# A change to a kernel

A Trainium2 kernel in Tile for eight cores. Each change is traced through the code before it is run; then its result is given, and at the end why.

## The inputs

From the reference program:

~~~python
D_MODEL = 2048
BATCH = 1
SEQ = 256
DEPTH = 1
N_META = 16
HEAD_DIM = 64
RWKV_HEADS = 16
RWKV_WIDTH = RWKV_HEADS * HEAD_DIM
FOX_HEADS = 16
FOX_WIDTH = FOX_HEADS * HEAD_DIM
DECAY_LORA = 96
AAA_LORA = 96
GATE_LORA = 256
D_FF = -(-8 * D_MODEL // (3 * 256)) * 256
Q_BLOCK = 128
RMS_EPS = 1e-6
GN_EPS = 64e-5
ATTN_SCALE = HEAD_DIM ** -0.5
RWKV_SPLITS = (RWKV_WIDTH, 2 * RWKV_WIDTH, 3 * RWKV_WIDTH,
               3 * RWKV_WIDTH + DECAY_LORA, 3 * RWKV_WIDTH + DECAY_LORA + AAA_LORA)
RWKV_COLS = 3 * RWKV_WIDTH + DECAY_LORA + AAA_LORA + GATE_LORA
FOX_SPLITS = (FOX_WIDTH, 2 * FOX_WIDTH, 3 * FOX_WIDTH)
FOX_COLS = 3 * FOX_WIDTH + FOX_HEADS
N_IN = RWKV_COLS + FOX_COLS + 2 * D_MODEL
kernel_name = 'hybrid_rwkv7_fox_meta_gated_block'
F32 = jnp.float32
_drawn_inputs = setup_float32
def setup_float32(seed: int = 0) -> dict:
    key = jax.random.key(0)
    ks = jax.random.split(key, 24)
    nrm = lambda k, shape, scale: jax.random.normal(k, shape, F32) * scale
    Dp = DEPTH
    return {
        'x': nrm(ks[0], (BATCH, SEQ, D_MODEL), 1.0),
        'meta_tokens': nrm(ks[1], (N_META, D_MODEL), 1.0),
        'norm1_g': 1.0 + nrm(ks[2], (Dp, D_MODEL), 0.05),
        'w_in': nrm(ks[3], (Dp, D_MODEL, N_IN), D_MODEL ** -0.5),
        'rwkv_mu': jax.random.uniform(ks[4], (Dp, RWKV_COLS), F32, 0.0, 1.0),
        'rwkv_w0': jax.random.uniform(ks[5], (Dp, RWKV_WIDTH), F32, -5.0, -1.0),
        'rwkv_w2': nrm(ks[6], (Dp, DECAY_LORA, RWKV_WIDTH), 0.5 * DECAY_LORA ** -0.5),
        'rwkv_a0': nrm(ks[7], (Dp, RWKV_WIDTH), 0.1),
        'rwkv_a2': nrm(ks[8], (Dp, AAA_LORA, RWKV_WIDTH), 0.5 * AAA_LORA ** -0.5),
        'rwkv_g2': nrm(ks[9], (Dp, GATE_LORA, RWKV_WIDTH), GATE_LORA ** -0.5),
        'rwkv_k_k': 0.85 + nrm(ks[10], (Dp, RWKV_WIDTH), 0.05),
        'rwkv_k_a': 1.0 + nrm(ks[11], (Dp, RWKV_WIDTH), 0.05),
        'rwkv_r_k': nrm(ks[12], (Dp, RWKV_HEADS, HEAD_DIM), 0.1),
        'rwkv_gn_w': 1.0 + nrm(ks[13], (Dp, RWKV_WIDTH), 0.05),
        'rwkv_gn_b': nrm(ks[14], (Dp, RWKV_WIDTH), 0.01),
        'fox_q_norm_g': 1.0 + nrm(ks[15], (Dp, HEAD_DIM), 0.05),
        'fox_k_norm_g': 1.0 + nrm(ks[16], (Dp, HEAD_DIM), 0.05),
        'fox_f_bias': jax.random.uniform(ks[17], (Dp, FOX_HEADS), F32, 1.0, 4.0),
        'w_branch_a': nrm(ks[18], (Dp, RWKV_WIDTH, D_MODEL), RWKV_WIDTH ** -0.5),
        'w_branch_b': nrm(ks[19], (Dp, FOX_WIDTH, D_MODEL), FOX_WIDTH ** -0.5),
        'w_o': nrm(ks[20], (Dp, D_MODEL, D_MODEL), D_MODEL ** -0.5),
        'norm2_g': 1.0 + nrm(ks[21], (Dp, D_MODEL), 0.05),
        'w_gate_up': nrm(ks[22], (Dp, D_MODEL, 2 * D_FF), D_MODEL ** -0.5),
        'w_down': nrm(ks[23], (Dp, D_FF, D_MODEL), D_FF ** -0.5),
    }
def setup_float32(seed=0):
    import zlib
    import numpy as np
    out = dict(_drawn_inputs(seed))
    spreads = {}
    factors = {'rwkv_w2': 6.449,
     'rwkv_a0': 4.238,
     'rwkv_k_k': 21.54,
     'rwkv_k_a': 3.464,
     'rwkv_gn_w': 3.502,
     'rwkv_gn_b': 28.693,
     'fox_q_norm_g': 7.979,
     'fox_k_norm_g': 5.95}
    for name, (base, spread) in spreads.items():
        noise = np.random.default_rng([zlib.crc32(name.encode()), seed]).standard_normal(out[name].shape)
        drawn = base * np.exp(spread * noise) if base else spread * noise
        out[name] = __import__('jax').numpy.asarray(drawn.astype(out[name].dtype))
    for name, factor in factors.items():
        out[name] = (out[name] * factor).astype(out[name].dtype)
    return out
def setup_inputs():
    return {k: jnp.asarray(v).astype(jnp.bfloat16) for k, v in setup_float32(0).items()}
~~~

## The kernel

This version passes the check below. Parts that the changes do not touch are left out, as marked.

~~~python
import ml_dtypes
import numpy as np
import concourse.bass as bass
from concourse import mybir
BF = mybir.dt.bfloat16
HF = mybir.dt.float16
F32 = mybir.dt.float32
ACT = mybir.ActivationFunctionType
ALU = mybir.AluOpType
AX = mybir.AxisListType
GROUPS = [list(range(8))]
ALL = ("core_a", "core_b", "hbm")
D = 2048
L = 272
KD = 16
DFF = 5632
FH = 704
C_R, C_K, C_V, C_LORA = 0, 1024, 2048, 3072
C_FQ, C_FK, C_FV, C_F, C_G = 3520, 4544, 5568, 6592, 6608
EXPC = float(np.exp(-0.5)) * 0.5
SEG = [(0, 16, 0), (16, 128, 17), (144, 128, 146)]
def input_shard_spec():
    return {
        "rwkv_w0": (None, ALL), "rwkv_w2": (None, None, ALL), "rwkv_a0": (None, ALL),
        "rwkv_a2": (None, None, ALL), "rwkv_g2": (None, None, ALL), "rwkv_k_k": (None, ALL),
        "rwkv_k_a": (None, ALL), "rwkv_r_k": (None, ALL, None), "rwkv_gn_w": (None, ALL),
        "rwkv_gn_b": (None, ALL), "w_branch_a": (None, None, ALL), "w_branch_b": (None, None, ALL),
        "w_o": (None, None, ALL), "norm2_g": (None, ALL), "w_down": (None, None, ALL),
        "x": (None, ALL, None),
    }
# ... lines 31 to 45 left out
def kernel(tc, ins, outs):
# ... lines 47 to 57 left out
    with ExitStack() as es:
# ... lines 59 to 64 left out
        def T(name, shape, dt=BF):
            return sb.tile(shape, dt, name=name)
        TP = T
        def PZ(shape=(128, 272), dt=F32):
            return psz.tile(list(shape), dt, name="z")
        def PW(shape=(128, 512), dt=F32):
            return psw.tile(list(shape), dt, name="w")
        def PM(shape=(128, 512), dt=F32):
            return psm.tile(list(shape), dt, name="m")
        def PT(shape=(128, 512), dt=F32):
            return pst.tile(list(shape), dt, name="t")
        mm = nc.tensor.matmul
        V, A, G = nc.vector, nc.scalar, nc.gpsimd
        LNEXP, TANH = "natural_log_exp_and_others", "exp_and_others"
# ... lines 79 to 81 left out
        def nosync(i, before):
            tc.add_manual_dep(i.ins, before.ins.name, mybir.DependencyInfo(
                mybir.DependencyClass.NoSync, mybir.DependencyReason.DATA), reason="table order")
        def rsqrt(out, in_, scale=1.0, eps=None, behind=None):
            n = in_.shape[0]
            if eps is None:
                ln = A.activation(out, in_, ACT.Ln, scale=scale)
            else:
                ln = A.activation(out, in_, ACT.Ln, scale=scale, bias=epst[0:n, eps:eps + 1])
            if behind is not None:
                nosync(ln, behind)
            return A.activation(out, out, ACT.Exp, scale=-0.5)
        e2 = tc.sbuf_pool(name="e2", bufs=1)
        e2_ = e2.__enter__()
        def T2(name, shape, dt=BF):
            return e2_.tile(shape, dt, name=name)
# ... lines 98 to 102 left out
        def T(name, shape, dt=BF):
            return wp_.tile(shape, dt, name=name)
        def after(dma, trig):
            tc.add_manual_dep(dma.ins, trig.ins.name, mybir.DependencyInfo(
                mybir.DependencyClass.Sync, mybir.DependencyReason.SCHED_ONLY), reason="send first")
# ... lines 108 to 110 left out
        def warm(n):
            p = PM((128, 256))
            for i in range(n):
                mm(p[:], ident, cb[:, 0:256], start=True, stop=True)
# ... lines 115 to 124 left out
        def wload(name, c0, n, k0=0, k1=KD):
            t = wt[name]
            d = nc.sync.dma_start(out=t[:, k0:k1, :], in_=win[0, :, bass.ds(c0, n)].rearrange("(k p) m -> p k m", p=128)[:, k0:k1, :])
            return t, d
# ... lines 129 to 140 left out
        def vload(j, n):
            t, r = (vecB, j - 3) if j < 7 else (vec, j - 7)
            nc.sync.dma_start(out=t[r:r + 1, :], in_=ins[n][0:1, :])
        vload(3, "rwkv_w0")
# ... lines 145 to 172 left out
        def gather(out, in_, pattern="R p f -> S p R f"):
            s = next(sems)
            inc = cc.remote_dma_broadcast_einops(out, in_, remote_sem=s, repeat=pattern)
            t = cc.last_trigger
            cc.wait_inc(s, inc, acquire=[out])
            return t
# ... lines 179 to 221 left out
        for i in range(8):
            o_ = xT[:, 2 * i:2 * i + 2, 16:272].rearrange("p k (r t) -> p k r t", r=8)
            i_ = xA[:].rearrange("p r (k t) -> p k r t", t=32)[:, 2 * i:2 * i + 2, :, :]
            if i in (2, 5):
                A.activation(o_, i_, ACT.Copy)
            else:
                V.tensor_copy(o_, i_)
        w_k, d = wload("w_k", pid * 128 + C_K, 128, 4, KD)
# ... lines 230 to 237 left out
        def proj(w, c0, m, t0=0, t1=L):
            p = PZ((m, t1 - t0))
            for k in range(KD):
                mm(p[:], w[:, k, c0:c0 + m], xT[:, k, t0:t1], start=(k == 0), stop=(k == KD - 1))
            return p
        def shifted(name, w, c0, m, j, out=None, p=None, dve=False):
            p = (proj(w, c0, m) if p is None else p)[0:m, :]
            t = T(name, [m, L], F32)
            if dve:
                V.tensor_scalar(t[:], p[:], om[0:m, j:j + 1], None, ALU.mult)
            else:
                A.activation(t[:], p[:], ACT.Copy, scale=om[0:m, j:j + 1])
            o_ = t if out is None else out
            fin_i = V.scalar_tensor_tensor(o_[:, 1:L], p[:, 0:L - 1], svA[0:m, j:j + 1], t[:, 1:L], ALU.mult, ALU.add)
            if out is not None:
# ... lines 253 to 300 left out
        def S(j, p0=0, p1=128):
            return sv[p0:p1, j:j + 1]
# ... lines 303 to 354 left out
        A.activation(zr[:], pr[:], ACT.Copy, scale=om[:, 0:1])
        def E3(e, off):
            return e[:, 17:275].rearrange("p (c t) -> p c t", c=2)[:, :, off:off + 128]
        def X3(x, p=slice(0, 128)):
            return x[p, 16:272].rearrange("p (c t) -> p c t", c=2)
# ... lines 360 to 363 left out
        def ab(c):
            c0, c1 = 144 * c, 144 + 128 * c
            V.scalar_tensor_tensor(kb[:, c0:c1], ag[:, c0:c1], S(5), rn[:, c0:c1], ALU.mult, ALU.mult)
            V.tensor_tensor(arc[:, c, 0, :], zE[:, c, :], rn[:, c1 - 128:c1], ALU.mult)
            return V.tensor_tensor(bt[:, c1 - 128:c1], kb[:, c1 - 128:c1], E3(Em, 1)[:, c, :], ALU.mult)
        def rc(c):
            z0, c1 = 144 * c or 1, 144 + 128 * c
            V.scalar_tensor_tensor(zr[:, z0:c1], pr[:, z0 - 1:c1 - 1], svA[:, 0:1], zr[:, z0:c1], ALU.mult, ALU.add)
            V.tensor_tensor(arc[:, c, 1, :], zr[:, c1 - 128:c1], E3(Ep, 1)[:, c, :], ALU.mult)
# ... lines 373 to 391 left out
        def filler():
            def piece(w, c0, t0=0, t1=L):
                p = PZ((128, t1 - t0))
                for k in range(KD):
                    mm(p[:], w[:, k, c0:c0 + 128], xT[:, k, t0:t1], start=(k == 0), stop=(k == KD - 1))
                    yield p
            def squares(p):
                n = p.shape[1]
                s = wk.tile([128, L], BF, name="fsq")
                A.activation(s[:, 0:n], p[:], ACT.Square)
                c = wk.tile([128, L], F32, name="fpc")
                V.tensor_copy(c[:, 0:n], p[:])
                return s[:, 0:n], c
            def rstd(s):
                n = s.shape[1]
                pm = PZ((128, n))
                mm(pm[:], bdm, s, start=True, stop=True)
                r = wk.tile([128, L], F32, name="frs")
                marks["ln"] = rsqrt(r[:, 0:n], pm[:], 1.0, 0, pre6)
                return r
# ... lines 412 to 463 left out
            def gate(i, b=None):
                w = (w_ga, w_gb)[i // 2]
                ts = slice(0, 256) if b is None else slice(128 * b, 128 * b + 128)
                for p in piece(w, 128 * (i % 2), 16 + ts.start, 16 + ts.stop):
                    yield
                if "tanh" in marks:
                    tc.keep_in_program_order(A.activation(th[:, i, ts], p[:], ACT.Tanh, scale=0.5))
                else:
                    (V.tensor_copy if i % 2 else A.copy)(gz[:, i, ts], p[:])
                    marks["gz"].append((i, ts))
            pe = {}
            def scores(h, b):
                nk = 144 + 128 * b
                p = (PM if b else PT)((128, L))
                mm(p[:, 0:nk], qT[:, 128 * b:128 * b + 128], kpd[:, h, 0:nk], start=True, stop=False)
                mm(p[:, 0:nk], selt[:, h, :], chl[:, 0:nk], start=False, stop=False)
                mm(p[:, nk - 128:nk], ident, neg, start=False, stop=True)
                nmx, sm = T(f"nmx{h}{b}", [128, 1], F32), T(f"sm{h}{b}", [128, 1], F32)
                V.tensor_reduce(nmx[:], p[:, 0:nk], AX.X, ALU.max, negate=True)
                pe[h, b] = T(f"pe{h}{b}", [128, L])
                A.activation(pe[h, b][:, 0:nk], p[:, 0:nk], ACT.Exp, bias=nmx[:], accum_out=sm[:])
                V.reciprocal(sm[:], sm[:])
                V.tensor_scalar(pe[h, b][:, 0:nk], pe[h, b][:, 0:nk], sm[:], None, ALU.mult)
            def mix(h):
                PTc0, PTc1, PTm = T(f"PTc0{h}", [128, 256]), T(f"PTc1{h}", [128, 128]), T(f"PTm{h}", [16, 256])
                pT = (PM if h else PT)((128, 640), BF)
                for b in range(2):
                    pn_ = pe[h, b]
# ... lines 492 to 495 left out
                if h:
                    A.activation(PTc0[:], pT[:, 0:256], ACT.Copy)
                    A.activation(PTc1[:], pT[:, 256:384], ACT.Copy)
                    A.activation(PTm[:], pT[0:16, 384:640], ACT.Copy)
                else:
                    V.tensor_copy(PTc0[:], pT[:, 0:256])
                    V.tensor_copy(PTc1[:], pT[:, 256:384])
                    V.tensor_copy(PTm[:], pT[0:16, 384:640])
                return PTc0, PTc1, PTm
            def apply(po, h, PTc0, PTc1, PTm):
                ph = slice(64 * h, 64 * h + 64)
                mm(po[ph, :], fvt[1][:, ph], PTc0[:], start=True, stop=False)
                mm(po[ph, 128:256], fvt[2][:, ph], PTc1[:], start=False, stop=False)
                mm(po[ph, :], fvt[0][:, ph], PTm[:], start=False, stop=True)
            def some(g, n):
                for _ in range(n):
                    if next(g, 1) == 1:
                        return
                    yield
# ... lines 515 to 544 left out
        def F(n):
            for _ in range(n):
                u = next(fill_, None)
                if isinstance(u, str):
                    return u
        def late_vectors():
            pv = PT((128, 7), BF)
            nc.tensor.transpose(pv[:], vec[:], ident[0:7, 0:7])
            A.activation(sv[:, 7:14], pv[:], ACT.Copy)
            nosync(V.tensor_copy(sv[64:128, 12:14], sv[0:64, 12:14]), marks["late"])
            V.tensor_scalar(gq[:], S(12), 0.125, None, ALU.mult)
# ... lines 556 to 558 left out
        def bcm(m):
            return m.rearrange("p (a f) -> p a f", a=1).to_broadcast([128, 2, 128])
        def half(c):
            H = (0, 1)
            def HT(n, shape=(128, 2, 128), dt=HF):
                return T(f"{n}_{c}", list(shape), dt)
# ... lines 565 to 568 left out
            if c:
                for h in H:
# ... lines 571 to 573 left out
                    mm(pH[h][:, 2, :], arc[ph, c, 0, :], bt[ph, sl], start=True, stop=True)
            else:
                for i, (lhs, rhs) in enumerate(((bt[:, sl], arc[:, c, 0, :]), (arc[:, c, 0, :], bt[:, sl]))):
                    for h in H:
# ... lines 578 to 610 left out
            def km(h):
                pK = PW((128, 2, 128))
                ph = slice(64 * h, 64 * h + 64)
                mm(pK[:].rearrange("p a t -> p (a t)"), kt[ph, sl], arc[ph, c, :, :].rearrange("p a t -> p (a t)"),
                   start=True, stop=True)
                V.tensor_tensor(KMs[c][:, h, :, :], pK[:], cb[:, 9 * 128:11 * 128].rearrange("p (m t) -> p m t", m=2), ALU.mult)
# ... lines 617 to 624 left out
            def xstep(name, lhs, rhs, dt=HF, add=True):
                px = PW((128, 2, 128))
                for h in H:
                    mm(px[:, h, :], lhs[:, h, :], rhs[:, h, :], start=True, stop=True)
                o = HT(name, dt=dt)
                if add:
                    V.tensor_tensor(o[:], px[:], rhs[:], ALU.add)
                else:
                    V.tensor_copy(o[:], px[:])
                return o
            X2T = xstep("X2T", AA2[:, 0], X1T)
            km(1)
            RHS = HT("RHS", dt=BF)
            def tok_v():
                pt = PT((128, 2, 128), BF)
                nc.tensor.transpose(pt[:, 0, :], zvb[:, sl], ident)
                nc.tensor.transpose(pt[:, 1, :], arc[:, c, 0, :], ident)
                vt[c + 1] = T(f"vt{c + 1}", [128, 128])
                A.activation(vt[c + 1][:], pt[:, 0, :], ACT.Copy)
                A.activation(RHS[:, :, 0:64], pt[:, 1, :].rearrange("p (h d) -> p h d", h=2), ACT.Copy)
            def tok_k():
                pt = PT((128, 2, 128), BF)
                nc.tensor.transpose(pt[:, 0, :], bt[:, sl], ident)
                nc.tensor.transpose(pt[:, 1, :], kt[:, sl], ident)
                bk = T(f"bk{c}", [128, 2, 128])
                A.activation(bk[:], pt[:], ACT.Copy)
                btk[c + 1], ktk[c + 1] = bk[:, 0, :], bk[:, 1, :]
# ... lines 652 to 673 left out
            MM = HT("MM", (128, 2, 2, 128))
            A.activation(MM[:], p[:], ACT.Copy)
            R = xstep("R0", X4T, RHS, BF, False)
# ... lines 677 to 685 left out
            R = xstep("R1", MM[:, 1], R, BF)
# ... lines 687 to 694 left out
            R = xstep("R2", M2[:, 1], R, BF)
# ... lines 696 to 699 left out
        def meta():
            H = (0, 1)
            yield
            A1T, A1, XT = [T("m" + n, [16, 2, 16], HF) for n in ("A1T", "A1", "X1T")]
            AKT, RHS = T("mAKT", [16, 2, 16]), T("mRHS", [16, 2, 64])
            def b16(m):
                return m[0:16, 0:16].rearrange("p (a f) -> p a f", a=1).to_broadcast([16, 2, 16])
            for h in H:
                p = (PT if h else PM)((16, 3, 16))
                ph = slice(64 * h, 64 * h + 64)
                mm(p[:, 0, :], btm[ph, :], arm[ph, :], start=True, stop=True)
                mm(p[:, 1, :], arm[ph, :], btm[ph, :], start=True, stop=True)
                mm(p[:, 2, :], ktm[ph, :], arm[ph, :], start=True, stop=True)
                V.tensor_tensor(A1T[:, h, :], p[:, 0, :], up_s[0:16, 0:16], ALU.mult)
                V.tensor_tensor(A1[:, h, :], p[:, 1, :], lo_d[0:16, 0:16], ALU.mult)
                V.tensor_tensor(AKT[:, h, :], p[:, 2, :], up_s[0:16, 0:16], ALU.mult)
            V.tensor_tensor(XT[:], A1T[:], b16(idh[:]), ALU.add)
            yield
            m3 = T("m3", [16, 3, 128])
            pt = PT((16, 3, 128), BF)
            for i, src in enumerate((zvb, btm, ktm)):
                nc.tensor.transpose(pt[:, i, :], src[:, 0:16], ident)
            A.activation(m3[:], pt[:], ACT.Copy)
            vt[0], btk[0], ktk[0] = m3[:, 0, :], m3[:, 1, :], m3[:, 2, :]
            a, aT = A1, A1T
            for lev in range(4):
                p = PM((16, 3, 2, 16))
                if lev:
                    for h in H:
                        mm(p[:, 2, h, :], a[:, h, :], XT[:, h, :], start=True, stop=True)
                if lev < 3:
                    for h in H:
                        mm(p[:, 0, h, :], aT[:, h, :], a[:, h, :], start=True, stop=True)
                        mm(p[:, 1, h, :], a[:, h, :], aT[:, h, :], start=True, stop=True)
                    n = T(f"mAA{lev}", [16, 2, 2, 16], HF)
                    V.tensor_copy(n[:], p[:, 0:2])
                    a, aT = n[:, 0], n[:, 1]
                if lev:
                    n = T(f"mX{lev}", [16, 2, 16], HF)
                    V.tensor_tensor(n[:], p[:, 2], XT[:], ALU.add)
                    XT = n
                if lev == 2:
                    pR = PW((16, 2, 64))
                    for h in H:
                        mm(pR[:, h, :], AKT[:, h, :], vt[0][:, 64 * h:64 * h + 64], start=True, stop=True)
                    A.activation(RHS[:], pR[:], ACT.Copy)
                yield
            p = PM((16, 2, 64))
            for h in H:
                mm(p[:, h, :], XT[:, h, :], RHS[:, h, :], start=True, stop=True)
            A.activation(Rm[:], p[:], ACT.Copy)
            yield
        def terms():
            rk = T("rk", [128, 256])
            G.tensor_tensor(rk[:], zr[:, 16:], kf[:, 16:], ALU.mult)
            G.tensor_scalar(rk[:], rk[:], S(9), None, ALU.mult)
            pgs = T("pgs", [128, 256], F32)
            bon = T("bon", [128, 256], F32)
            pgw = T("pgw", [128, 256], F32)
            out_terms.extend([bon, pgw])
            yield
            for i in range(2):
                tc.keep_in_program_order(A.activation(tg[64 * i:64 * i + 64, :, :], loA[:, 3 + i:7:2, 16:], ACT.Exp, scale=-1.0))
                yield
            A.activation(tg, tg, ACT.Ln, bias=1.0)
            yield
            tgb = T("tgb", [128, 2, 256])
            A.activation(tgb[:], tg, ACT.Exp, scale=-1.0)
            yield
            pg = PT((128, 256))
            for i in range(2):
                mm(pg[:], g2[:, i, :], tgb[:, i, :], start=(i == 0), stop=(i == 1))
            A.activation(pgs[:], pg[:], ACT.Copy)
            yield
            pb = PW((128, 256))
            mm(pb[:], bd1, rk[:], start=True, stop=True)
            A.activation(bon[:], pb[:], ACT.Copy)
            G.tensor_tensor(bon[:], bon[:], zvb[:, 16:], ALU.mult)
            G.tensor_scalar(bon[:], bon[:], S(8), None, ALU.add)
            G.tensor_tensor(bon[:], bon[:], pgs[:], ALU.mult)
            G.tensor_scalar(pgw[:], pgs[:], S(7), None, ALU.mult)
        out_terms = []
        gens = [half(0), half(1), meta(), terms()]
        next(gens[0])
        F(4)
        next(gens[0])
        F(12)
        late_vectors()
        next(gens[1])
        F(4)
        next(gens[2])
        next(gens[3])
        fills = [4, 4, 0, 0]
        while gens:
            keep = []
            for g, n in zip(gens, fills):
                if next(g, 1) is None:
                    F(n)
                    keep.append((g, n))
            gens, fills = [k[0] for k in keep], [k[1] for k in keep]
        bon, pgw = out_terms
        s_ = next(sems)
        inc = cc.remote_dma_broadcast_einops(xoc[:], xr[:], remote_sem=s_, rearrange="R P S F -> S P R F")
        nosync(cc.triggers[-1], marks["late"])
        cc.wait_inc(s_, inc, acquire=[xoc[:]])
        PH = [slice(0, 64), slice(64, 128)]
        esc = T("esc", [128, 2], F32)
        nosync(V.tensor_tensor(esc[:, 0:1], Ep[:, 16:17], Em[:, 17:18], ALU.mult), marks["late"])
        nosync(V.tensor_tensor(esc[:, 1:2], Ep[:, 145:146], Em[:, 146:147], ALU.mult), marks["late"])
        id2 = TP("id2", [32, 32])
        V.tensor_scalar(id2[:], ident[0:32, 0:32], 2.0, None, ALU.mult)
        S0 = [T("S00", [128, 64]), T("S01", [128, 64])]
        ya = TP("ya", [128, 256])
        GT = T("GT", [128, 64])
        Q = T("Q", [128, 2, 128])
        def qmix(c):
            pQ = PW((128, 128))
            for h, ph in enumerate(PH):
                mm(pQ[ph, :], R3[c][:, h, 0:64], RBTs[c][:, h, :], start=True, stop=True)
            V.tensor_tensor(Q[:, c, :], pQ[:], arc[:, c, 1, :], ALU.add)
        def outs_(c):
            cs = slice(128 * c, 128 * c + 128)
            pY = PW((128, 128))
            for h, ph in enumerate(PH):
                mm(pY[ph, :], R3[c][:, h, 64:128], RBTs[c][:, h, :], start=True, stop=False)
                mm(pY[ph, :], vt[c + 1][:, ph], KMs[c][:, h, 1, :], start=False, stop=False)
            yield
            for h, ph in enumerate(PH):
                mm(pY[ph, :], S0[c][ph, :], Q[ph, c, :], start=False, stop=True)
            yb = T(f"yb{c}", [128, 128])
            V.tensor_copy(yb[:], pY[:])
            yield
            pc = PW((128, 128))
            mm(pc[:], cen, yb[:], start=True, stop=True)
            sqy = T(f"sqy{c}", [128, 128])
            A.activation(sqy[:], pc[:], ACT.Square)
            cpg = T(f"cpg{c}", [128, 128], F32)
            V.tensor_tensor(cpg[:], pc[:], pgw[:, cs], ALU.mult)
            yield
            pvv = PW((128, 128))
            mm(pvv[:], bdm, sqy[:], start=True, stop=True)
            rgn = T(f"rgn{c}", [128, 128], F32)
            marks["rgn"] = rsqrt(rgn[:], pvv[:], 1.0, 1)
            V.tensor_tensor(cpg[:], cpg[:], rgn[:], ALU.mult)
            marks["ya"] = V.tensor_tensor(ya[:, cs], cpg[:], bon[:, cs], ALU.add)
            yield
        pG = PW((128, 64))
        for h, ph in enumerate(PH):
            mm(pG[ph, :], R3[0][:, h, 0:64], btk[1][:, ph], start=True, stop=True)
        for h, ph in enumerate(PH):
            V.tensor_tensor(GT[ph, :], pG[ph, :], ident[ph, ph], ALU.add)
        pS = PW((128, 64))
        for h, ph in enumerate(PH):
            mm(pS[ph, :], btk[0][:, ph], Rm[:, h, :], start=True, stop=False)
            mm(pS[ph, :], ktk[0][:, ph], vt[0][:, ph], start=False, stop=True)
        V.tensor_scalar(S0[0][:], pS[:], esc[:, 0:1], None, ALU.mult)
        qmix(0)
        qmix(1)
        y0, y1 = outs_(0), outs_(1)
        next(y0)
        F(4)
        pS1 = PW((128, 64))
        for h, ph in enumerate(PH):
            mm(pS1[ph, :], btk[1][:, ph], R3[0][:, h, 64:128], start=True, stop=False)
            mm(pS1[ph, :], ktk[1][:, ph], vt[1][:, ph], start=False, stop=False)
            mm(pS1[ph, :], GT[ph, :], S0[0][ph, :], start=False, stop=True)
        V.tensor_scalar(S0[1][:], pS1[:], esc[:, 1:2], None, ALU.mult)
        next(y0)
        next(y1)
        F(4)
        next(y1)
        next(y0)
        F(4)
        next(y1)
        next(y0)
        F(4)
        next(y1)
        rgn_i, ya_i = marks["rgn"], marks["ya"]
        gather(yaA[:], ya[:])
        while "fox" not in marks:
            F(1)
        yb_i = marks["yb"]
        gather(ybA[:], ybt[:])
        pre = tc.keep_in_program_order(A.preload_act_table_set(TANH))
        nosync(pre, rgn_i)
        nosync(pre, marks["ln"])
        marks["tanh"] = True
        for i, ts in marks["gz"]:
            tc.keep_in_program_order(A.activation(th[:, i, ts], gz[:, i, ts], ACT.Tanh, scale=0.5))
        while F(1) != "g3":
            pass
        wp.__exit__(None, None, None)
        e2.__exit__(None, None, None)
        lp = es.enter_context(tc.sbuf_pool(name="late", bufs=1, reuse_waits="tile"))
        def TL(name, shape, dt=BF):
            return lp.tile(shape, dt, name=name)
        T = TL
        wg = [TL(f"wg{i}", [128, 4, 640]) for i in range(4)]
        wgu6 = TL("wgu6", [128, KD, 128])
        hdA = [TL(f"hdA{i}", [128, 8, 256]) for i in range(5)] + [TL("hdA5", [128, 8, 256])]
        fin0 = TL("fin0", [128, 8, 256])
        wu = [TL(f"wu{i}", [128, 4, 640]) for i in range(4)]
        wd = TL("wd", [128, 5, 8, 256])
        wd6 = TL("wd6", [128, 4, 256])
        fin = [fin0, TL("fin1", [128, 8, 256])]
        gu = ins["w_gate_up"][0].rearrange("(k p) m -> p k m", p=128)
        dn = ins["w_down"][0].rearrange("(r q) m -> q r m", q=FH)
        late = []
        for w, off in ((wg, 0), (wu, DFF)):
            for i in range(4):
                for a, b in ([(0, 4)] if off == 0 or i < 3 else [(0, 2), (2, 4)]):
                    late.append((w[i][:, a:b], gu[:, 4 * i + a:4 * i + b, bass.ds(pid * FH + off, 640)]))
        late.append((wgu6[:, :, 0:64], gu[:, :, bass.ds(pid * FH + 640, 64)]))
        late.append((wgu6[:, :, 64:128], gu[:, :, bass.ds(pid * FH + DFF + 640, 64)]))
        for i in range(5):
            late.append((wd[:, i, :, :], dn[128 * i:128 * i + 128]))
        for i in range(2):
            late.append((wd6[64 * i:64 * i + 64], dn[640:704, i::2, :]))
        late = iter(late)
        hist = []
        def flow(n, trig=None):
            for _ in range(n):
                o_, i_ = next(late)
                d = nc.sync.dma_start(out=o_, in_=i_)
                if trig is not None:
                    after(d, trig)
                    trig = None
                if len(hist) >= 2:
                    after(d, hist[-2])
                hist.append(d)
        flow(5)
        flow(2, yb_i)
        mg, h2n = [[T(f"{n}{b}", [128, 2, 128]) for b in range(2)] for n in ("mg", "h2n")]
        h2 = T("h2", [128, 2, 256], F32)
        sq2 = T("sq2", [128, 2, 256])
        TB = [slice(0, 128), slice(128, 256)]
        tt_ = {}
        def branch(i, b):
            w, y = ((wa, yaA), (wb, ybA))[i // 2]
            p = PW((128, 2, 128))
            for m in range(2):
                for k in range(8):
                    mm(p[:, m, :], w[:, k, 128 * m:128 * m + 128], y[:, k, TB[b]], start=(k == 0), stop=(k == 7))
            tt_[i, b] = T(f"t{i}{b}", [128, 2, 128], F32)
            V.scalar_tensor_tensor(tt_[i, b][:], th[:, i:i + 2, TB[b]], 1.0, p[:], ALU.add, ALU.mult)
        def merge(b):
            mg_i = V.tensor_tensor(mg[b][:], tt_[0, b][:], tt_[2, b][:], ALU.add)
            if b:
                flow(1, mg_i)
            gather(mgA[b], mg[b][:].rearrange("p m t -> p (m t)"))
        es.enter_context(tc.manual_schedule(engines={mybir.EngineType.DVE}))
        g2h = T("g2h", [128, 2], F32)
        V.tensor_scalar(g2h[:], sv[:, 10:12], 0.5, None, ALU.mult)
        idf = T("idf", [128, 128], F32)
        V.tensor_copy(idf[:], ident)
        branch(0, 0)
        branch(0, 1)
        branch(2, 0)
        merge(0)
        F(100)
        branch(2, 1)
        merge(1)
        po = []
        for b in range(2):
            p = PW((128, 2, 128))
            po.append(p)
            for m in range(2):
                for r in range(4):
                    mm(p[:, m, 32 * r:32 * r + 32], xoc[:, 4 * b + r, 128 * m:128 * m + 128], id2[:], start=(m == 0 and r == 0), stop=False)
        warm(3)
        for b, ts in enumerate(TB):
            p = po[b]
            g_ = mgA[b].rearrange("p r (m t) -> p r m t", m=2)
            for m in range(2):
                for k in range(KD):
                    mm(p[:, m, :], wo[:, k, 128 * m:128 * m + 128], g_[:, k // 2, k % 2, :], start=False, stop=(m == 1 and k == KD - 1))
            h2_i = V.tensor_tensor(h2n[b][:], p[:], g2h[:].rearrange("p (m o) -> p m o", o=1).to_broadcast([128, 2, 128]), ALU.mult)
            if b == 0:
                flow(1, h2_i)
            gather(h2A[:, b], h2n[b][:].rearrange("p m t -> p (m t)"))
            A.activation(sq2[:, :, ts], p[:], ACT.Square, scale=0.5)
            A.activation(h2[:, :, ts], p[:], ACT.Copy, scale=0.5)
        pss = PT((1, 256))
        pht = PM((128, 2, 256))
        def sumsq(b):
            for m in range(2):
                mm(pss[:, TB[b]], ones[:, 0:1], sq2[:, m, TB[b]], start=(m == 0), stop=(m == 1))
        def residual(b):
            for m in range(2):
                nc.tensor.transpose(pht[:, b, 128 * m:128 * m + 128], h2[:, m, TB[b]], idf[:])
        flow(9, h2_i)
        h2t = T("h2t", [128, 2, 256], F32)
        residual(0)
        sumsq(0)
        hb = h2A[:].rearrange("p b r (m t) -> p r m b t", m=2)
        def ffn_mm(p, w, c0, b):
            for k in range(KD):
                wk_ = w[k // 4][:, k % 4, c0:c0 + 128] if w is not wgu6 else w[:, k, c0:c0 + 128]
                o_, i_ = (p[:].rearrange("p (b t) -> p b t", b=2), hb[:, k // 2, k % 2]) if b is None else (p[:, TB[b]], hb[:, k // 2, k % 2, b])
                mm(o_, wk_, i_, start=(k == 0), stop=(k == KD - 1))
        def act_hidden(hd, pgt, pup, m, u0):
            g = wk.tile([128, 256], F32, name="gg")
            u = wk.tile([128, 256], F32, name="uu")
            t = wk.tile([128, 256], F32, name="tt")
            V.tensor_tensor(g[0:m, :], pgt, rst2[0:m, :], ALU.mult)
            A.activation(t[0:m, :], g[0:m, :], ACT.Tanh, scale=0.5)
            V.tensor_tensor(u[0:m, :], pup, rst2[u0:u0 + m, :], ALU.mult)
            V.scalar_tensor_tensor(t[0:m, :], t[0:m, :], 1.0, g[0:m, :], ALU.add, ALU.mult)
            V.tensor_tensor(hd, t[0:m, :], u[0:m, :], ALU.mult)
        hd = [T(f"hd{i}", [128 if i < 5 else 64, 256]) for i in range(6)]
        first = [(PZ((128, 256)), PW((128, 256))) for i in range(2)]
        for j in range(2):
            for i in range(2):
                ffn_mm(first[i][0], wg, 128 * i, j)
                ffn_mm(first[i][1], wu, 128 * i, j)
                if j == 0 and i == 0:
                    sumsq(1)
                    ssl = T("ssl", [1, 256], F32)
                    A.activation(ssl[:], pss[:], ACT.Copy)
                    gather(ssA[:], ssl[:], "R p f -> S (R p) f")
                if j == 1 and i == 0:
                    prs = PT((128, 256))
                    sshi, sslo = T("sshi", [8, 256]), T("sslo", [8, 256])
                    V.tensor_copy(sshi[:], ssA[:])
                    V.tensor_tensor(sslo[:], ssA[:], sshi[:], ALU.subtract)
                    mm(prs[:], ones[0:8, :], sshi[:], start=True, stop=False)
                    mm(prs[:], ones[0:8, :], sslo[:], start=False, stop=True)
                    rst2 = T("rst2", [128, 256], F32)
                    tc.keep_in_program_order(A.preload_act_table_set(LNEXP))
                    rsqrt(rst2[:], prs[:], 1.0 / D, 0)
                    tc.keep_in_program_order(A.preload_act_table_set(TANH))
        residual(1)
        A.activation(h2t[:], pht[:], ACT.Copy)
        col.__exit__(None, None, None)
        cc = es.enter_context(tc.collective(replica_groups=GROUPS, shared_outs=[t[:] for t in hdA[0:5] + fin] + [hdA[5][0:64]], sems=10))
        sems = iter(cc.sems)
        ORD = (0, 1, 2, 3, 5, 4)
        for i in ORD:
            if i < 2:
                pgt, pup = first[i]
            elif i < 5:
                pgt, pup = PZ((128, 256)), PW((128, 256))
                for w, p in ((wg, pgt), (wu, pup)):
                    ffn_mm(p, w, 128 * i, None)
            else:
                p = PZ((128, 256))
                ffn_mm(p, wgu6, 0, None)
            if i < 5:
                act_hidden(hd[i][:], pgt[:], pup[:], 128, 0)
            else:
                act_hidden(hd[i][:], p[0:64, :], p[64:128, :], 64, 64)
            gather(hdA[i][:] if i < 5 else hdA[i][0:64], hd[i][:])
            if i == 5:
                nc.sync.dma_start(out=hdA[5][64:128, 0:8:2, :], in_=hdA[5][0:64, 1:8:2, :])
        def down(b, c0, c1):
            po = PW((128, c1 - c0))
            for i in ORD:
                for r in range(8 if i < 5 else 4):
                    w, h = (wd[:, i, r, c0:c1], hdA[i][:, r]) if i < 5 else (wd6[:, r, c0:c1], hdA[i][:, 2 * r])
                    mm(po[:], h[:, TB[b]], w, start=(i == 0 and r == 0), stop=(i == 4 and r == 7))
            ob = T(f"ob{b}{c0}", [128, c1 - c0])
            V.scalar_tensor_tensor(ob[:], po[:], 0.5, h2t[:, b, c0:c1], ALU.mult, ALU.add)
            gather(fin[b][:, :, c0:c1], ob[:])
        for b, cuts in enumerate(((0, 256), (0, 128, 192, 256))):
            for c0, c1 in zip(cuts[:-1], cuts[1:]):
                down(b, c0, c1)
            nc.scalar.dma_start(out=outs[0][0, 128 * b:128 * b + 128, :].rearrange("p (r c) -> p r c", r=8), in_=fin[b][:])
~~~

## The check

Each version is built for the chip and then run in the instruction-level simulator with its race detector on. The run must end, and the outputs must be finite and agree with the reference within bounds. A version can fail by a data race, a semaphore race, a deadlock, NaN or inf, wrong values, a read of memory that it has not written, or a refusal by the build. The simulator fills memory that was never written with NaN and refuses most reads of bytes that still belong to an earlier tile. Tile gives a tile its slot at its first write; tiles of one tag take their slots in the order in which the code first writes them, while other ready work may be reordered; a deadlock over slots is found when the kernel is built.

## Change 1, to the kernel above

~~~diff
--- before.py
+++ after.py
@@ -907,7 +907,7 @@
         late = []
         for w, off in ((wg, 0), (wu, DFF)):
             for i in range(4):
-                for a, b in ([(0, 4)] if off == 0 or i < 3 else [(0, 2), (2, 4)]):
+                for a, b in ([(0, 4)] if off == 0 or i == 1 else [(0, 2), (2, 4)]):
                     late.append((w[i][:, a:b], gu[:, 4 * i + a:4 * i + b, bass.ds(pid * FH + off, 640)]))
         late.append((wgu6[:, :, 0:64], gu[:, :, bass.ds(pid * FH + 640, 64)]))
         late.append((wgu6[:, :, 64:128], gu[:, :, bass.ds(pid * FH + DFF + 640, 64)]))
@@ -944,8 +944,7 @@
             V.scalar_tensor_tensor(tt_[i, b][:], th[:, i:i + 2, TB[b]], 1.0, p[:], ALU.add, ALU.mult)
         def merge(b):
             mg_i = V.tensor_tensor(mg[b][:], tt_[0, b][:], tt_[2, b][:], ALU.add)
-            if b:
-                flow(1, mg_i)
+            flow(1, mg_i)
             gather(mgA[b], mg[b][:].rearrange("p m t -> p (m t)"))
         es.enter_context(tc.manual_schedule(engines={mybir.EngineType.DVE}))
         g2h = T("g2h", [128, 2], F32)
@@ -987,7 +986,7 @@
         def residual(b):
             for m in range(2):
                 nc.tensor.transpose(pht[:, b, 128 * m:128 * m + 128], h2[:, m, TB[b]], idf[:])
-        flow(9, h2_i)
+        flow(10, h2_i)
         h2t = T("h2t", [128, 2, 256], F32)
         residual(0)
         sumsq(0)
~~~

### Trace

1. The diff, hunk by hunk.
 - Hunk 1: the `late` list. For `off == DFF`, the tiles `wu[0]` and `wu[2]` now load as two pieces `(0, 2), (2, 4)`. Before, only `wu[3]` did. `wu[1]` stays whole.
 - Hunk 2: `merge(b)` calls `flow(1, mg_i)` for both values of `b`, not only for `b == 1`.
 - Hunk 3: `flow(9, h2_i)` becomes `flow(10, h2_i)`.
 - Buffers touched: `wu[0..3]`, and the timing of `wgu6`, `wd`, `wd6`. No shape, tag, pool or PSUM tile changes.

2. Length of `late`. Before: `wg` 4, `wu` 3 + 2 = 5, `wgu6` 2, `wd` 5, `wd6` 2, total 18. After: `wu` is 2 + 1 + 2 + 2 = 7, total 20.

3. Does the number of draws match? Before: `flow(5)`, `flow(2, yb_i)`, merge(1) 1, `b == 0` 1, `flow(9, h2_i)`: 5 + 2 + 1 + 1 + 9 = 18. After: 5 + 2 + 1 + 1 + 1 + 10 = 20. The iterator is drained exactly, so `next(late)` never raises StopIteration and no weight piece is left unloaded.

4. Do the pieces cover `wu`? For i = 0: `w[0][:, 0:2]` from `gu[:, 0:2, ...]` and `w[0][:, 2:4]` from `gu[:, 2:4, ...]`. For i = 2: `gu[:, 8:10]` and `gu[:, 10:12]` into `wu[2]`. For i = 3: `gu[:, 12:14]` and `gu[:, 14:16]`. Destination and source both are [128, 2, 640], the form `wu[3]` already had. `ffn_mm` reads `w[k // 4][:, k % 4, c0:c0 + 128]` for k = 0..15; every k is written by some piece, before its first read in program order, since all draws end at `flow(10, h2_i)` and the first `ffn_mm` stands later.

5. The order of draws, by hand. Entries 0-3 are `wg0..3`; 4 and 5 are the halves of `wu0`; 6 `wu1`; 7, 8 `wu2`; 9, 10 `wu3`; 11, 12 `wgu6`; 13-17 `wd`; 18, 19 `wd6`.
 - `flow(5)`: entries 0-4.
 - `flow(2, yb_i)`: 5 and 6, with 5 after `yb_i`.
 - merge(0): 7. merge(1): 8. `h2_i` for b = 0: 9. `flow(10, h2_i)`: 10-19.

 Each DMA with two predecessors also gets `after(d, hist[-2])`. For entry 7 that is entry 5; for the last, 19, entry 17. All edges point backward in program order.

6. Could the new edge close a cycle? Entry 7 waits on `mg_i` of b = 0, a VectorE add whose inputs are `tt_[0, 0]` and `tt_[2, 0]`. Those depend on `branch(0, 0)` and `branch(2, 0)`, hence `yaA`, `ybA`, `wa`, `wb`, `th`. None reads `wu` or `wgu6`. The `F(100)` that follows merge(0) runs the rest of the filler, whose full body is left out; its uses precede the late pool's weights in kind, and any DMA it issues on sync would be queued behind entry 7, which still waits only on earlier work. `mg_i` itself needs nothing from `F(100)`, because it is traced before it and VectorE is under `manual_schedule` in code order. No cycle.

7. Does the gather for b = 0 suffer? `gather(mgA[b], ...)` is traced after `flow(1, mg_i)`. The broadcast reads `mg[0]`, written by `mg_i`; entry 7 reads DRAM and writes `wu[2][:, 0:2]`. No shared bytes. The edge is `DependencyClass.Sync`, so it makes the DMA wait for the add, and it uses a semaphore generated by Tile; the collective semaphores drawn from `sems` are unchanged in number, since `gather` is called as often as before.

8. Is space reclaimed too early? The `late` pool with `reuse_waits="tile"` opens after `wp` and `e2` close. First writes of `wu[2]` and `wu[3]` now come at another point: `wu[2]` by entry 7 (merge 0). Before, entries 4-6 were `wu0..2`, so `wu[2]` was first written inside `flow(2, yb_i)`, `wu[3]` by merge(1). Each name has its own tag and one buffer, so the slot order among them does not contend; a later write only leaves older tenants more time to finish. `wg` and `wu[0]` keep their draws. The filler's remaining work in `F(100)` reads tiles of a pool that this code shows closed or left, and the moved entry 7 writes to the same address earlier than before in no case.

9. Crossbar or ordering hazards: plain copies, HWDGE. Two halves of one tile write disjoint bytes, so the lack of ordering between DMAs that the Trainium skill's DMA page describes is harmless here; readers wait on both pieces by Tile's tracking. Tile tracks two more in-flight DMAs, and the `hist[-2]` chain caps how many run.

10. Weighing. No certain fault appears. The riskiest access is the read of `wu[2][:, 2:4]` by `ffn_mm`, written by entry 8, issued in merge(1), well before. The count 20 = 20 closes it. The forecast is a pass, with a small remainder for race-detector effects of the moved DMAs.

Verdict before the run: it passes the check (chance of passing: 88 in 100).

### Result

The version passed the check.

## Why change 1 passed

A near version read memory that it had not written, or went out of bounds:

~~~text
concourse.bass_interp.WorkerFailure: Worker process crashed during simulation: 1 (exit code 1), 2 (exit code 1), 3 (exit code 1), 4 (exit code 1), 8 (exit code 1)
Worker 1 raised RuntimeError: Attempt to read data for sbuf tensor wd6_1160 (id: 215) accessed memory that's potentially conflicting with
- KM1_446 (line 104, id: 93)
- RB0_447 (line 104, id: 94)
~~~

From that version to this one:

~~~diff
--- before.py
+++ after.py
@@ -987,5 +987,5 @@
             for m in range(2):
                 nc.tensor.transpose(pht[:, b, 128 * m:128 * m + 128], h2[:, m, TB[b]], idf[:])
-        flow(9, h2_i)
+        flow(10, h2_i)
         h2t = T("h2t", [128, 2, 256], F32)
         residual(0)
~~~

The easiest break is the draw count. `flow` takes one entry of `late` per trip by `next(late)`, so the calls together must equal the length of the list. Splitting `wu[0]` and `wu[2]` lengthens it from 18 entries to 20. The unconditional `flow(1, mg_i)` adds one draw and `flow(10, h2_i)` another: 5 + 2 + 1 + 1 + 1 + 10 = 20. This count comes from the code.

The near version differs only in `flow(9, h2_i)`: 19 draws against 20 entries. The iterator raises no error. The entry left over is the last appended, `wd6[64 * i:64 * i + 64]` for i = 1, so partitions 64 to 127 of `wd6` are never loaded. `down` reads `wd6[:, r, c0:c1]` over all 128 partitions. The message names that read of `wd6_1160` and the earlier tiles `KM1_446` and `RB0_447`. The check's rule, that a read of bytes still belonging to an earlier tile is refused, decides it. `flow(9, h2_i)` also stands in the kernel before the change, but there 18 entries meet 18 draws.

The added edge closes no cycle in the printed lines: `mg_i` reads `tt_[0, b]` and `tt_[2, b]`, which come from `branch`, and `branch` reads no tile of `late`.

On a chip. No chip run of this version is shown, and a pass in the simulator leaves that open.

The trace in hindsight. The forecast was right. Steps 2 and 3 decided it: 20 entries, 20 draws; step 4 tied the full drain to the reads.

Step 8 is false in "`wg` and `wu[0]` keep their draws": entry 4 held all of `wu[0]`; now its second half is entry 5, drawn by `flow(2, yb_i)` and placed after `yb_i`. Step 9 is false in "two more in-flight DMAs": there are two more in all, 20 against 18, while each after the second is tied to the one two before it.

Steps 6 and 8 rest on a guess about the filler, whose body is partly left out ("in kind", "closed or left"). The result settles that doubt for the check: no cycle and no conflict was reported.

To carry over. When a change splits or merges pieces of a list of loads drained by counted calls, add up the entries and the draws anew; one draw short leaves the last piece unloaded without an error from the iterator.
